# A change to a kernel

A Trainium2 kernel in raw Bass. Each change is traced through the code before it is run; then its result is given, and at the end why.

## The inputs

From the reference program:

~~~python
D_MODEL = 1024
BATCH = 1
SEQ = 256
DEPTH = 1
N_MEM = 256
HEAD_DIM = 64
FOX_HEADS = D_MODEL // HEAD_DIM
FOX_W = FOX_HEADS * HEAD_DIM
SB_HEADS = D_MODEL // HEAD_DIM
SB_W = SB_HEADS * HEAD_DIM
LRU_W = D_MODEL
LRU_BLOCKS = D_MODEL // HEAD_DIM
LRU_BW = LRU_W // LRU_BLOCKS
LRU_CONV = 4
LRU_C = 8.0
MEM_HEADS = 4
MEM_HD = D_MODEL // MEM_HEADS
MEM_W = MEM_HEADS * MEM_HD
N_BRANCH = 4
BRANCH_W = D_MODEL
D_FF = ((8 * D_MODEL // 3 + 255) // 256) * 256
FFN_CONV = 3
Q_BLOCK = 128
EPS = 1e-6
N_IN = 3 * FOX_W + FOX_HEADS + 2 * LRU_W + 3 * SB_W + MEM_W + N_BRANCH * D_MODEL
DEPTH_2 = 2
GRID_W = 64
CTX_LEN = 256
BRANCH_W_2 = 512
NA_HEADS = 8
NA_DH = BRANCH_W_2 // NA_HEADS
NA_WIN_R = 8
NA_WIN_C = 16
DA_HEADS = 4
DA_DH = 64
DA_VD = 2 * DA_DH
DA_QK = DA_HEADS * 2 * DA_DH
GM_GROUPS = 4
GM_CHUNK = 128
GM_GW = BRANCH_W_2 // GM_GROUPS
N_BRANCH_2 = 3
N_EXPERTS = 16
EC_CAPACITY = 2
EXPERT_FF = 1024
ROPE_THETA = 10000.0
ROPE_AXIS = DA_DH // 2
N_MOD = 6
def setup_inputs(seed=0):
    out = dict(first_inputs(seed))
    for name, value in second_inputs(seed + 1).items():
        if name != "x":
            out[name + "_2"] = value
    return out
def setup_inputs(seed=0):
    import zlib
    import numpy as np
    out = dict(_drawn_inputs(seed))
    spreads = {}
    factors = {'attn_norm_g': 5.416,
     'mem_norm_g': 8.0,
     'fox_q_norm_g': 8.0,
     'fox_k_norm_g': 8.0,
     'lru_conv_b': 4.619,
     'lru_b_a': 21.411,
     'lru_b_x': 8.0,
     'mem_q_norm_g': 8.0,
     'mem_k_norm_g': 8.0,
     'b_gate': 8.0,
     'ffn_norm_g': 4.198,
     'ffn_conv_b': 8.0,
     'g_norm1_2': 3.32,
     'g_norm2_2': 4.277,
     'na_rpb_2': 25.742,
     'da_lam_q1_2': 7.172,
     'da_lam_k1_2': 8.0,
     'da_lam_q2_2': 5.335,
     'da_lam_k2_2': 43.196,
     'da_subln_g_2': 25.078,
     'gm_ln_g_2': 5.86,
     'gm_ln_b_2': 8.0,
     'gm_b_s_2': 3.535}
    for name, (base, spread) in spreads.items():
        noise = np.random.default_rng([zlib.crc32(name.encode()), seed]).standard_normal(out[name].shape)
        drawn = base * np.exp(spread * noise) if base else spread * noise
        out[name] = jnp.asarray(drawn.astype(out[name].dtype))
    for name, factor in factors.items():
        out[name] = (out[name] * factor).astype(out[name].dtype)
    return out
~~~

## The kernel

This version passes the check below. Parts that the changes do not touch are left out, as marked.

~~~python
from contextlib import ExitStack, contextmanager
import numpy as np
import concourse.bass as bass
from concourse import mybir
F32 = mybir.dt.float32
F32R = mybir.dt.float32r
ACT = mybir.ActivationFunctionType
ALU = mybir.AluOpType
AX = mybir.AxisListType
P = 128
D = 1024
DC = D // P
T = 256
TT = T // P
HD = 64
HEADS = D // HD
FF = 2816
FC = FF // P
LAYERS = 2
BW = 512
BC = BW // P
NA_HEADS = BW // HD
EXPERTS = 16
CAP = 2 * T // EXPERTS
MODC = 6 * DC
GRID = 64
# ... lines 27 to 35 stand in the diff
WK_WORDS = 20736
CONSTS = {}
_at = 0
for _name, _n in (("ident", P), ("tri", P), ("ones", P), ("swap", P), ("causal", 2 * T),
                  ("sb_add", 2 * T), ("sb_neg", 2 * T), ("cos", T), ("sin", T), ("before", 2 * T),
                  ("slots", CAP), ("head_sum", DC * 16), ("row_sum", 4 * 16)):
    CONSTS[_name] = (_at, _at + _n)
    _at += _n
N_CONST = _at
PAR1 = {}
_at = 0
for _name, _n in (("attn_g", DC), ("mem_g", DC), ("ffn_g", DC), ("fox_q_g", 1), ("fox_k_g", 1),
                  ("mem_q_g", 2), ("mem_k_g", 2), ("conv_w", 4 * DC), ("conv_b", DC), ("b_a", DC),
                  ("b_x", DC), ("lam", DC), ("b_gate", 4 * DC), ("ffn_w", 3 * FC), ("ffn_b", FC),
                  ("b_forget", 1), ("w_forget", DC * 16)):
    PAR1[_name] = (_at, _at + _n)
    _at += _n
N_PAR1 = _at
PAR2 = {}
_at = 0
for _name, _n in (("b_ada", MODC), ("g1", DC), ("g2", DC), ("subln", 1), ("b_s", 4), ("lam_q", 2),
                  ("lam_k", 2), ("w_router", DC * 16), ("g_final", DC), ("c", DC * 2)):
    PAR2[_name] = (_at, _at + _n)
    _at += _n
N_PAR2 = _at
N_PAR = max(N_PAR1, N_PAR2)
# ... lines 62 to 74 stand in the diff
    RAW[_lo + LAYER_PIECES - EXPERTS * EXPERT_PIECES:_lo + LAYER_PIECES] = True
RAW_BEFORE = np.concatenate([[0], np.cumsum(RAW)])
assert ADA_PIECES % 8 == 0 and EXPERT_PIECES % 8 == 0
class Cursor:
    def __init__(self, who):
        self.who = who
        self.p = 0
        self.s = 0
        self.g = 0
        self.i = None
        self.pieces_per = 0
        self.banks_per = 0
        self.rounds = {}
        self.stage = 0
    def base(self, kind):
        return self.rounds.get(kind, 0)
    def add(self, kind, n):
        self.rounds[kind] = self.base(kind) + n
    def piece_use(self, piece, k=0, unit=1, period=4):
        v = unit * (piece // period + k)
        return v if self.i is None else v + self.i * (unit * (self.pieces_per // period))
    def split_use(self, piece, k=0):
        v = (piece - int(RAW_BEFORE[piece])) // 4 + k
        return v if self.i is None else v + self.i * (self.pieces_per // 4)
    def bank(self):
        return self.g % NB
    def bank_use(self, k=0):
        v = self.g // NB + k
        return v if self.i is None else v + self.i * self.banks_per
def one(i):
    return slice(i, i + 1) if isinstance(i, int) else bass.ds(i, 1)
def span(i, n):
    return slice(i * n, i * n + n) if isinstance(i, int) else bass.ds(i * n, n)
def build(nc, a, out):
    ctx = ExitStack()
    with ctx:
        sb = lambda name, shape: ctx.enter_context(nc.sbuf_tensor(name, shape, F32))
        sem = lambda name: ctx.enter_context(nc.semaphore(name))
        with ExitStack() as place:
            ring = place.enter_context(nc.sbuf_tensor("ring", [P, R, WORDS], F32))
            WK = place.enter_context(nc.sbuf_tensor("WK", [P, WK_WORDS], F32))
        ring_lo = ctx.enter_context(nc.sbuf_tensor("ring_lo", [P, R, WORDS], F32R))
        WKR = ctx.enter_context(nc.sbuf_tensor("WKR", [P, WK_WORDS], F32R))
        piece_hi = ctx.enter_context(nc.sbuf_tensor("piece_hi", [P, 4, PIECE], F32R))
        A = ctx.enter_context(nc.sbuf_tensor("A", [P, 2, DC, 2 * T], F32R))
        AH, AL = A[:, 0], A[:, 1]
        XT = sb("XT", [P, DC, 2 * T])
        const = sb("const", [P, N_CONST])
        sel = sb("sel", [16, 16, P])
        head_sel = sb("head_sel", [16, DC, P])
        par = sb("par", [P, N_PAR])
        MOD = sb("MOD", [P, MODC, 2])
        gmod = sb("gmod", [P, DC, 2])
        small = sb("small", [P, 64])
        rowst = sb("rowst", [16, 2 * T])
        ps = ctx.enter_context(nc.psum_tensor("ps", [P, 8, 512], F32))
        def cst(name):
            lo, hi = CONSTS[name]
            return const[:, lo:hi]
        def p1(name, c=0, n=1):
            lo = PAR1[name][0] + c
            return par[:, lo:lo + n]
        def p2(name, c=0, n=1):
            lo = PAR2[name][0] + c
            return par[:, lo:lo + n]
        ident = cst("ident")
        ones = cst("ones")
        def wk(at, *shape):
            n = int(np.prod(shape))
            v = WK[:, at:at + n]
            if len(shape) == 1:
                return v
            names = "abcd"[:len(shape)]
            return v.rearrange(f"p ({' '.join(names)}) -> p {' '.join(names)}",
                               **{x: s for x, s in zip(names[1:], shape[1:])})
        def f32(x):
            return x.bitcast(F32)
        landed = [sem(f"landed{s}") for s in range(R)]
        hi_done = [sem(f"hi_done{j}") for j in range(4)]
        lo_done = [sem(f"lo_done{j}") for j in range(4)]
        piece_used = [sem(f"piece_used{j}") for j in range(4)]
        bank_full = [sem(f"bank_full{b}") for b in range(NB)]
        bank_free = [sem(f"bank_free{b}") for b in range(NB)]
        stage_done = sem("stage_done")
        loads = sem("loads")
        first_loads = sem("first_loads")
        const_load = sem("const_load")
        stored = sem("stored")
        act_step = sem("act_step")
        dve_step = sem("dve_step")
        pool_step = sem("pool_step")
        att_scores = sem("att_scores")
        att_nmax = sem("att_nmax")
        att_read = sem("att_read")
        att_exp = sem("att_exp")
        att_probs = sem("att_probs")
        att_turned = sem("att_turned")
        att_copied = sem("att_copied")
        att_y = sem("att_y")
        att_saved = sem("att_saved")
        sb_y = sem("sb_y")
        sb_saved = sem("sb_saved")
        sb_z = sem("sb_z")
        sb_abs = sem("sb_abs")
        sb_ln = sem("sb_ln")
        sb_l = sem("sb_l")
        sb_incl = sem("sb_incl")
        sb_logw = sem("sb_logw")
        sb_w = sem("sb_w")
        norm_sq = sem("norm_sq")
        norm_sd = sem("norm_sd")
        norm_r = sem("norm_r")
        x_hi = sem("x_hi")
        x_lo = sem("x_lo")
        y_hi = sem("y_hi")
        y_lo = sem("y_lo")
        moe_h = sem("moe_h")
        moe_g = sem("moe_g")
        moe_silu = sem("moe_silu")
        moe_hid = sem("moe_hid")
        moe_turned = sem("moe_turned")
        moe_copied = sem("moe_copied")
        moe_y = sem("moe_y")
        moe_saved = [sem(f"moe_saved{h}") for h in range(2)]
        lam_prod = sem("lam_prod")
        lru_xc = sem("lru_xc")
        lru_ri = sem("lru_ri")
        lru_gates = sem("lru_gates")
        lru_a = sem("lru_a")
        lru_om = sem("lru_om")
        lru_root = sem("lru_root")
        fox_z = sem("fox_z")
        fox_e = sem("fox_e")
        fox_cum = sem("fox_cum")
        rope_r = sem("rope_r")
        raw_gates = sem("raw_gates")
        silu_c = sem("silu_c")
        split_c = sem("split_c")
        normed = sem("normed")
        ln_var = sem("ln_var")
        ln_sd = sem("ln_sd")
        ln_done = sem("ln_done")
        aff_logits = sem("aff_logits")
        aff_exp = sem("aff_exp")
        affinities = sem("affinities")
        h2_hi = sem("h2_hi")
        h2_lo = sem("h2_lo")
        onehot = sem("onehot")
        no_context = sem("no_context")
        conv_done = sem("conv_done")
        silu_done = sem("silu_done")
        gate_used = sem("gate_used")
        looped = [att_scores, att_nmax, att_read, att_exp, att_probs, att_turned, att_copied,
                  att_y, att_saved, sb_y, sb_saved, sb_z, sb_abs, sb_ln, sb_l,
                  sb_incl, sb_logw, sb_w]
        class Steps:
            def __init__(self, eng, sem):
                self.eng, self.sem, self.n, self.i, self.per = eng, sem, 0, None, 0
            def __call__(self, ins):
                ins.then_inc(self.sem, 1)
                self.n += 1
# ... lines 236 to 242 stand in the diff
                if steps:
                    steps.i, steps.per, s0 = i, steps_per, steps.n
                yield i
            assert cur.p - p0 == pieces and cur.g - g0 == banks, (cur.p - p0, cur.g - g0)
            if steps:
                assert steps.n - s0 == steps_per, steps.n - s0
                steps.n += steps_per * (n - 1)
                steps.i = None
            cur.p += pieces * (n - 1)
            cur.s = cur.p + ahead
            cur.g += banks * (n - 1)
            cur.i = None
        def barrier(eng, cur):
            eng.drain().then_inc(stage_done, 1)
# ... lines 257 to 270 stand in the diff
            cur.s += 1
        def next_piece(eng, cur, n=1):
            for _ in range(n):
                cur.p += 1
                if RAW[cur.s]:
                    cur.s += 1
                    continue
                if cur.who == "act":
                    split_hi(eng, cur)
# ... lines 280 to 288 stand in the diff
            ins.then_inc(piece_used[(cur.p - 1) % 4], 1)
        def past_raw(eng, cur, n):
            cur.p += n
            while cur.s < cur.p + AHEAD:
                if RAW[cur.s]:
                    cur.s += 1
                elif cur.who == "act":
                    split_hi(eng, cur)
# ... lines 297 to 303 stand in the diff
        def three(out_, l, r, first, last):
            nc.tensor.matmul(out_, l[0], r[0], start=first, stop=False)
            nc.tensor.matmul(out_, l[0], r[1], start=False, stop=False)
            return nc.tensor.matmul(out_, l[1], r[0], start=False, stop=last)
        def bank_parts(pe, cur, parts, turn=False):
            b = cur.bank()
            if cur.g >= NB:
                pe.wait_ge(bank_free[b], cur.bank_use())
            for rows, at, n, pairs in parts:
                for k, (l, r) in enumerate(pairs):
                    if turn:
                        last = nc.tensor.transpose(ps[0:rows, b, at:at + n], l, r)
                    else:
                        last = nc.tensor.matmul(ps[0:rows, b, at:at + n], l, r,
                                                start=(k == 0), stop=(k == len(pairs) - 1))
            last.then_inc(bank_full[b], 1)
            cur.g += 1
        def read_bank(eng, cur, mine, op, piece=False):
            b = cur.bank()
            if mine:
                eng.wait_ge(bank_full[b], cur.bank_use(1))
                if piece:
                    eng.sem_inc(piece_used[cur.p % 4], 1)
                op(ps[:, b, :]).then_inc(bank_free[b], 1)
            cur.g += 1
            if piece:
                next_piece(eng, cur)
        def skip_fm(eng, cur, banks, kc=DC):
            for j in range(banks):
                read_bank(eng, cur, False, None, piece=(kc == DC or j % 2 == 1))
        def fm_banks(pe, cur, moving, n, banks, kc=DC, ready=None):
            for c in range(banks):
                b = cur.bank()
                if cur.g >= NB:
                    pe.wait_ge(bank_free[b], cur.bank_use())
                for k in range(kc):
                    block = c * kc + k
                    if block % 8 == 0:
                        hi, lo = piece_of(pe, cur)
                    if ready and c == 0:
                        ready(k)
                    at = slice(block % 8 * P, (block % 8 + 1) * P)
                    last = three(ps[:, b, 0:n], (hi[:, at], lo[:, at]), moving(k), k == 0, k == kc - 1)
                    if block % 8 == 7 and k < kc - 1:
                        last.then_inc(piece_used[(cur.p - 1) % 4], 1)
                last.then_inc(bank_full[b], 1)
                cur.g += 1
        def in_a(c0=0):
            return lambda n: lambda k: (AH[:, k, c0:c0 + n], AL[:, k, c0:c0 + n])
        def tm_tile(pe, cur, t0, tt):
            banks = [(cur.g + m) % NB for m in range(tt)]
            for j in range(4):
                hi, lo = piece_of(pe, cur)
                for m in range(tt):
                    if j == 0 and cur.g + m >= NB:
                        pe.wait_ge(bank_free[banks[m]], (cur.g + m) // NB)
                    tok = slice(t0 + m * P, t0 + (m + 1) * P)
                    for q in range(2):
                        k, w = 2 * j + q, slice(q * 512, q * 512 + 512)
                        last = three(ps[:, banks[m], :], (AH[:, k, tok], AL[:, k, tok]), (hi[:, w], lo[:, w]),
                                     k == 0, k == DC - 1)
                    if j == 3:
                        last.then_inc(bank_full[banks[m]], 1)
                if j < 3:
                    last.then_inc(piece_used[(cur.p - 1) % 4], 1)
            cur.g += tt
        def copies(eng, who, cur, dst, banks, n, scale=1.0, func=None, tm=False):
            if tm:
                next_piece(eng, cur, 3)
            for j in range(banks):
                def op(bank, j=j):
                    if who == "act":
                        return nc.scalar.activation(dst(j), bank[:, 0:n], func or ACT.Copy, scale=scale)
                    return nc.vector.tensor_scalar(dst(j), bank[:, 0:n], scale, None, ALU.mult)
                mine = who == "act" if func or j % 2 == 0 else who == "dve"
                read_bank(eng, cur, mine, op, piece=not tm or j == banks - 1)
        def split_x_act(act, cur, groups):
            for src_, hi in groups:
# ... lines 382 to 416 left out
        def att_pe(pe, cur, at):
            nk, n = at["nk"], at["n"]
            kc = nk // P
# ... lines 420 to 434 left out
            def turn(r):
                t = t_of(r, nk)
                pe.wait_ge(att_probs, CREDIT + base + r + 1)
                for j, heads in enumerate(chunks):
                    pe.wait_ge(att_copied, CREDIT + cbase + r * len(chunks) + j)
                    col = 0
                    for a in heads:
                        for k in range(kc):
# ... lines 443 to 468 left out
        def att_act(act, cur, steps, at):
            nk, n = at["nk"], at["n"]
            kc = nk // P
# ... lines 472 to 485 left out
            def copy(r):
                for j, heads in enumerate(chunks):
                    act.wait_ge(att_turned, CREDIT + cbase + r * len(chunks) + j + 1)
                    act.wait_ge(att_y, CREDIT + base + r)
                    words = len(heads) * kc * T
                    if words == 1024 and kc == 4:
# ... lines 492 to 553 left out
        def pair_att(n, nk, q, q0, k, k0, v, v0, y, y0, bias=None, diff=False):
            kc = nk // P
# ... lines 556 to 558 left out
            def pv(r):
                if diff:
                    return [(0, slice(0, P), 0, [(v[:, v0 + k_, r * P:(r + 1) * P], pt_all[:, 0, k_, :])
                                                 for k_ in range(kc)])]
                return [(a, slice(64 * a, 64 * a + 64), 0,
                         [(v[:, v0 + k_, r * P + 64 * a:r * P + 64 * a + 64], pt_all[:, a, k_, :])
                          for k_ in range(kc)]) for a in range(2)]
# ... lines 566 to 591 left out
        def main_norm_pe(pe, cur, n, split=True):
            b = cur.bank()
            if cur.g >= NB:
# ... lines 595 to 602 left out
        def main_norm_act(act, cur, steps, n, shift=None, split=True):
# ... lines 604 to 607 left out
            act.wait_ge(bank_free[g % NB], g // NB + 1)
# ... lines 609 to 624 left out
        def main_norm_dve(dve, cur, steps, n, gain, shift=None, split=True):
# ... lines 626 to 662 left out
        def head_norm_pe(pe, cur, h, between=lambda: None):
# ... lines 664 to 678 left out
        def head_norm_act(act, cur, steps, h, after_squares=lambda: None, between=lambda: None):
# ... lines 680 to 688 left out
        def qk_written(eng, cur, behind=0):
            for g in (cur.g - behind - 2, cur.g - behind - 1):
                eng.wait_ge(bank_free[g % NB], g // NB + 1)
        def head_norm_dve(dve, cur, steps, h, between=lambda: None):
# ... lines 693 to 716 left out
        def qk_pe(pe, cur, kq=0, kk=0, ready=None):
            fm_banks(pe, cur, in_a(kq)(T), T, DC, ready=ready)
            fm_banks(pe, cur, in_a(kk)(T), T, DC)
        def v_pe(pe, cur, kv=0):
            for _ in range(2):
                tm_tile(pe, cur, kv, TT)
        def qk_read(eng, who, cur, q_scale=1.0):
# ... lines 724 to 737 left out
        def forget_dve(dve, cur, steps):
# ... lines 739 to 741 left out
            dve.wait_ge(bank_free[(cur.g - 1) % NB], (cur.g - 1) // NB + 1)
# ... lines 743 to 834 left out
            flat = lambda x: x.rearrange("p a k t -> p (a k t)")
            for r in range(-1, SB_ROUNDS):
                if r + 1 < SB_ROUNDS:
                    L, z = SB_L[(r + 1) % 2], z_ps[(r + 1) % 2]
                    dve.wait_ge(sb_y, CREDIT + r - 2)
                    dve.wait_ge(sb_abs, CREDIT + r + 2)
                    steps(nc.vector.tensor_tensor(SB_Z[(r + 1) % 4], z, add, ALU.add))
                if r >= 0:
                    Z = SB_Z[r % 4]
                    dve.wait_ge(sb_incl, CREDIT + r + 1)
                    nc.vector.tensor_tensor(Z, Z, incl_ps, ALU.add).then_inc(sb_logw, 1)
                if r + 1 < SB_ROUNDS:
                    dve.wait_ge(sb_ln, CREDIT + r + 2)
                    dve.wait_ge(sb_incl, CREDIT + r)
                    steps(nc.vector.scalar_tensor_tensor(flat(L), flat(z), 0.0, flat(SB_LN[(r + 1) % 2]), ALU.max,
                                                         ALU.add))
                    nc.vector.tensor_tensor(L, L, neg, ALU.mult).then_inc(sb_l, 1)
        LX, LG, LXC, LR, LI, LA = (wk(2048 * j, DC, T) for j in range(6))
        LW = wk(18688, 2, DC, P)
        LY = YT[:, 1]
        sp8 = small[:, 16:24]
        def lru_pe(pe, cur):
            pe.wait_ge(loads, 16 * LOADS["lru_w"])
            for c in range(DC):
                pe.wait_ge(lru_xc, c + 1)
                bank_parts(pe, cur, [(P, g * T, T, [(LW[:, g, c, :], LXC[:, c, :])]) for g in range(2)])
        def lru_start_act(act, cur, steps):
            tmp = small[:, 24:32]
            steps(nc.scalar.activation(tmp, p1("lam", 0, DC), ACT.Abs))
            steps(nc.scalar.activation(tmp, tmp, ACT.Exp, scale=-1.0))
            nc.scalar.activation(tmp, tmp, ACT.Ln, bias=1.0).then_inc(lru_ri, 1)
        def lru_act(act, cur, steps):
            for c in range(DC):
                def op(bank, c=c):
                    nc.scalar.activation(LR[:, c, :], bank[:, 0:T], ACT.Sigmoid, bias=p1("b_a", c))
                    return nc.scalar.activation(LI[:, c, :], bank[:, T:2 * T], ACT.Sigmoid, bias=p1("b_x", c))
                read_bank(act, cur, True, op)
            act.drain().then_inc(lru_gates, 1)
            act.wait_ge(lru_om, 1)
            nc.scalar.activation(LA[:, :, :], LR[:, :, :], ACT.Exp).then_inc(lru_a, 1)
            steps(nc.scalar.activation(LR[:, :, :], LR[:, :, :], ACT.Tanh, scale=-1.0))
            act.drain().then_inc(lru_a, 1)
            act.wait_ge(lru_om, 2)
            nc.scalar.activation(LR[:, :, :], LR[:, :, :], ACT.Sqrt).then_inc(lru_root, 1)
        def lru_start_dve(dve, cur, steps):
            nlm = small[:, 32:40]
            steps(nc.vector.tensor_scalar(nlm, p1("lam", 0, DC), -1.0, 0.0, ALU.mult, ALU.max))
            dve.wait_ge(lru_ri, 1)
            steps(nc.vector.tensor_tensor(sp8, nlm, small[:, 24:32], ALU.add))
            steps(nc.vector.tensor_scalar(sp8, sp8, -LRU_C, None, ALU.mult))
        def lru_conv_dve(dve, cur, steps, g, c):
            dve.wait_ge(bank_free[g % NB], g // NB + 1)
            steps(nc.vector.tensor_scalar(LXC[:, c, :], LX[:, c, :], p1("conv_w", 3 * DC + c),
                                          p1("conv_b", c), ALU.mult, ALU.add))
            for j in range(1, 4):
                ins = nc.vector.scalar_tensor_tensor(
                    LXC[:, c, j:T], LX[:, c, 0:T - j], p1("conv_w", (3 - j) * DC + c), LXC[:, c, j:T],
                    ALU.mult, ALU.add)
                if j < 3:
                    steps(ins)
            ins.then_inc(lru_xc, 1)
        def lru_dve(dve, cur, steps):
            skip_banks(cur, DC)
            dve.wait_ge(lru_gates, 1)
            for c in range(DC):
                ins = nc.vector.tensor_scalar(LR[:, c, :], LR[:, c, :], sp8[:, c:c + 1], None, ALU.mult)
            ins.then_inc(lru_om, 1)
            dve.wait_ge(lru_xc, DC)
            steps(nc.vector.tensor_tensor(LI[:, :, :], LI[:, :, :], LXC[:, :, :], ALU.mult))
            dve.wait_ge(lru_a, 2)
            steps(nc.vector.tensor_tensor(LXC[:, :, :], LA[:, :, :], LA[:, :, :], ALU.mult))
            flat = lambda x: x.rearrange("p a t -> p (a t)")
            nc.vector.scalar_tensor_tensor(flat(LR), flat(LXC), 1.0, flat(LR), ALU.add, ALU.mult)\
                .then_inc(lru_om, 1)
            dve.wait_ge(lru_root, 1)
            steps(nc.vector.tensor_tensor(LI[:, :, :], LI[:, :, :], LR[:, :, :], ALU.mult))
            for c in range(DC):
                ins = nc.vector.tensor_tensor_scan(LXC[:, c, :], LA[:, c, :], LI[:, c, :], 0.0, ALU.mult, ALU.add)
# ... lines 913 to 919 stand in the diff
                for i in range(branches):
                    one_branch(i)
        def y_split(kc, n):
            v = WKR[:, 6400:6400 + 4096].rearrange("p (s k t) -> p s k t", s=2, k=kc)
            return v[:, 0, :, 0:n], v[:, 1, :, 0:n]
        def merge_pe(pe, cur, branches, kc, n):
            yh, yl = y_split(kc, n)
            def one_branch(i):
                for h in range(2):
                    fm_banks(pe, cur, in_a()(n), n, 4)
                    if h == 0:
                        pe.wait_ge(y_lo, cur.base("y") + 1 + i)
                    fm_banks(pe, cur, lambda k: (yh[:, k, :], yl[:, k, :]), n, 4, kc)
            merge_loop(pe, cur, branches, kc, one_branch)
            cur.add("y", branches)
        def merge_act(act, cur, branches, kc, n, y, bias):
            yh, _ = y_split(kc, n)
            def one_branch(i):
                for h in range(2):
                    act.wait_ge(gate_used, cur.base("merge") + 1 + h + i * 2)
                    if h == 0:
                        nc.scalar.activation(yh, y[:, one(i), :, 0:n].squeeze(1), ACT.Copy).then_inc(y_hi, 1)
                    for j in range(4):
                        def op(bank, j=j):
                            b = {} if bias is None else {"bias": bias(i, 4 * h + j)}
                            return nc.scalar.activation(GATE[:, j, 0:n], bank[:, 0:n], ACT.Sigmoid, **b)
                        read_bank(act, cur, True, op, piece=True)
                    skip_fm(act, cur, 4, kc)
            merge_loop(act, cur, branches, kc, one_branch)
            cur.add("merge", 2 * branches + 1)
        def merge_dve(dve, cur, steps, branches, kc, n, y):
            yh, yl = y_split(kc, n)
            steps(nc.vector.memset(MIXT[:, :, 0:n], 0.0))
            dve.drain().then_inc(gate_used, 1)
            cur.add("merge", 1)
            def one_branch(i):
                dve.wait_ge(y_hi, cur.base("y") + 1 + i)
                nc.vector.tensor_tensor(yl, y[:, one(i), :, 0:n].squeeze(1), f32(yh), ALU.subtract).then_inc(y_lo, 1)
                for h in range(2):
                    skip_fm(dve, cur, 4)
                    dve.wait_ge(bank_free[(cur.g - 1) % NB], cur.bank_use(0 if cur.g % NB == 0 else 1))
                    for j in range(4):
                        def op(bank, j=j):
                            steps(nc.vector.tensor_tensor(GATE[:, j, 0:n], GATE[:, j, 0:n], bank[:, 0:n], ALU.mult))
                            m = MIXT[:, 4 * h + j, 0:n]
                            return nc.vector.tensor_tensor(m, m, GATE[:, j, 0:n], ALU.add)
                        read_bank(dve, cur, True, op, piece=(kc == DC or j % 2 == 1))
                    dve.drain().then_inc(gate_used, 1)
            merge_loop(dve, cur, branches, kc, one_branch, steps=steps, per=8)
            cur.add("merge", 2 * branches)
            cur.add("y", branches)
        def out_pe(pe, cur, n):
            def ready(k):
                if k % 4 == 0:
                    pe.wait_ge(x_lo, cur.base("x") + k // 4 + 1)
            fm_banks(pe, cur, in_a()(n), n, DC, ready=ready)
            cur.add("x", 2)
        def out_act(act, cur, n):
            split_x_act(act, cur, [(MIXT[:, c:c + 4, 0:n], AH[:, c:c + 4, 0:n]) for c in (0, 4)])
            skip_fm(act, cur, DC)
        def out_dve(dve, cur, n, gain=None):
            split_x_dve(dve, cur, [(MIXT[:, c:c + 4, 0:n], AH[:, c:c + 4, 0:n], AL[:, c:c + 4, 0:n]) for c in (0, 4)])
            for h in range(2):
                for j in range(4):
                    c = 4 * h + j
                    def op(bank, c=c):
                        if gain is None:
                            return nc.vector.tensor_tensor(XT[:, c, 0:n], XT[:, c, 0:n], bank[:, 0:n], ALU.add)
                        for st in range(n // T):
                            tok = slice(st * T, (st + 1) * T)
                            ins = nc.vector.scalar_tensor_tensor(XT[:, c, tok], bank[:, tok], gain(c, st),
                                                                 XT[:, c, tok], ALU.mult, ALU.add)
                        return ins
                    read_bank(dve, cur, True, op, piece=True)
        FG_RAW = wk(0, 2, T)
        FH = wk(512, FC, T)
        UPS = FC // 2
# ... lines 997 to 1000 left out
        def up_loop(eng, cur, tile_, steps=None, per=0):
            with loop(eng, cur, 2, pieces=16, banks=16, steps=steps, steps_per=4 * per) as i:
# ... lines 1003 to 1015 left out
        def up_dve(dve, cur, steps):
# ... lines 1017 to 1019 left out
            def tile_(n):
# ... lines 1021 to 1025 left out
                for j in range(2):
# ... lines 1027 to 1037 left out
                    dve.wait_ge(bank_full[g % NB], cur.bank_use(1 + g // NB - cur.g // NB))
                    dve.sem_inc(piece_used[cur.p % 4], 1)
# ... lines 1040 to 1074 left out
        def ada_pe(pe, cur):
            pe.wait_ge(split_c, cur.base("ada") + 1)
            filled = []
            def product(g):
                b = cur.bank()
                if cur.g >= NB:
# ... lines 1081 to 1113 left out
        def ada_dve(dve, cur, steps, layer):
            nc.vector.memset(CS[:, :, :], 0.0).then_inc(silu_c, 1)
            dve.wait_ge(loads, 16 * LOADS["par"][layer])
            pieces = ADA_PIECES // 3
            def rows(g):
                cur.p += pieces
                dve.wait_ge(bank_full[cur.bank()], cur.bank_use(1))
                dve.sem_inc(piece_used[(cur.p - 1) % 4], 1)
# ... lines 1122 to 1141 left out
        def proj2_pe(pe, cur, nq, ready=None, between=lambda: None):
# ... lines 1143 to 1146 left out
        def proj2_read(eng, who, cur, nq, between=lambda: None):
# ... lines 1148 to 1159 left out
        def rope_pe(pe, cur):
            assert NB == 2 * BC
# ... lines 1162 to 1185 left out
        def lam_dve(dve, cur, steps, lam_init, g):
            dve.wait_ge(bank_free[g % NB], g // NB + 1)
# ... lines 1188 to 1218 left out
        def gmlp_mix_pe(pe, cur, tt, layer):
# ... lines 1220 to 1223 left out
            for m in range(tt):
                g = cur.g - tt
                pe.wait_ge(bank_free[g % NB], g // NB + 1)
# ... lines 1227 to 1254 left out
        def route_pe(pe, cur, st):
# ... lines 1256 to 1266 left out
            pe.wait_ge(bank_free[g % NB], g // NB + 1)
# ... lines 1268 to 1282 left out
        def route_act(act, cur, steps, st):
# ... lines 1284 to 1292 left out
            for m in range(tt):
                if m == 0:
                    act.wait_ge(bank_free[(cur.g - 1) % NB], (cur.g - 1) // NB + 1)
# ... lines 1296 to 1315 left out
        def route_dve(dve, cur, steps, st):
# ... lines 1317 to 1321 left out
            dve.wait_ge(bank_full[g % NB], g // NB + 1)
            lg = ps[:, g % NB, 0:16 * tt].rearrange("p (m e) -> p m e", m=tt)
# ... lines 1324 to 1333 left out
            for e in range(EXPERTS):
                if e >= 2:
                    dve.wait_ge(bank_free[(cur.g - 2) % NB], (cur.g - 2) // NB + 1)
# ... lines 1337 to 1349 left out
            dve.wait_ge(bank_free[(cur.g - 1) % NB], (cur.g - 1) // NB + 1)
# ... lines 1351 to 1362 left out
            for b in range(NB):
                last = cur.g - 1 - (cur.g - 1 - b) % NB
                dve.wait_ge(bank_full[b], last // NB + 1)
# ... lines 1366 to 1418 left out
        def experts_act(act, cur, st):
# ... lines 1420 to 1424 left out
                ins.then_inc(moe_saved[1], 1)
            for e in range(EXPERTS):
                n = e0 + e
                act.wait_ge(moe_h, n + 1)
                act.sem_inc(piece_used[(p0 + 24 * e + 7) % 4], 1)
                if n >= 1:
                    act.wait_ge(moe_hid, n)
                nc.scalar.activation(SG, ps[:, 2 * (e % 2), :], ACT.Silu).then_inc(moe_silu, 1)
                if e > 0:
                    save(e - 1)
                act.wait_ge(moe_turned, n + 1)
                if n >= 1:
                    act.wait_ge(moe_y, n)
                nc.scalar.activation(HIDT, ps[:, 4 + e % 2, :].rearrange("p (c s) -> p c s", c=4), ACT.Copy).then_inc(moe_copied, 1)
            save(EXPERTS - 1)
            past_raw(act, cur, EXPERTS * EXPERT_PIECES)
            cur.add("moe", EXPERTS)
        def experts_dve(dve, cur, st):
            e0, p0 = cur.base("moe"), cur.p
            def save(e):
                dve.wait_ge(moe_y, e0 + e + 1)
                dve.sem_inc(piece_used[(p0 + 24 * e + 23) % 4], 1)
                for s in range(st):
                    ins = save_expert(e, s, 0, nc.vector.tensor_copy)
                ins.then_inc(moe_saved[0], 1)
            for e in range(EXPERTS):
                n = e0 + e
                if e > 0:
                    save(e - 1)
                dve.wait_ge(moe_g, n + 1)
                dve.sem_inc(piece_used[(p0 + 24 * e + 15) % 4], 1)
                dve.wait_ge(moe_silu, n + 1)
                if n >= 2:
                    dve.wait_ge(moe_turned, n - 1)
                nc.vector.tensor_tensor(HID[:, e % 2, :], SG, ps[:, 2 * (e % 2) + 1, :], ALU.mult).then_inc(moe_hid, 1)
            save(EXPERTS - 1)
            past_raw(dve, cur, EXPERTS * EXPERT_PIECES)
            cur.add("moe", EXPERTS)
        def scatter_pe(pe, cur, st):
            for c in range(DC):
                bank_parts(pe, cur, [(P, s * T, T, [(YE[:, s, g, c * P:(c + 1) * P], GT[:, s, g, :]) for g in range(4)])
                                     for s in range(st)])
        def scatter_dve(dve, cur, st):
            for c in range(DC):
                def op(bank, c=c):
                    for s in range(st):
                        tok = slice(s * T, (s + 1) * T)
                        ins = nc.vector.scalar_tensor_tensor(XT[:, c, tok], bank[:, tok], MOD[:, 5 * DC + c, s:s + 1],
                                                             XT[:, c, tok], ALU.mult, ALU.add)
                    return ins
                read_bank(dve, cur, True, op)
        OUT = wk(8192, TT, D)
        def turn_out_pe(pe, cur):
            for m in range(TT):
                for h in range(2):
                    bank_parts(pe, cur, [(P, c * P, P, [(HF[:, 4 * h + c, m * P:(m + 1) * P], ident)])
                                         for c in range(4)], turn=True)
        def turn_out_act(act, cur):
            for m in range(TT):
                for h in range(2):
                    read_bank(act, cur, True, lambda bank, m=m, h=h: nc.scalar.activation(
                        OUT[:, m, h * 512:(h + 1) * 512], bank, ACT.Copy))
        LOADS = {"start": 3, "cum_out": 4, "cum_in": 5, "lru_w": 6}
        LOADS["par"] = [8 + 5 * l for l in range(LAYERS)]
        LOADS["nab"] = [LOADS["par"][l] + 1 for l in range(LAYERS)]
        LOADS["ln"] = [LOADS["par"][l] + 4 for l in range(LAYERS)]
        block = ctx.enter_context(nc.Block())
        ended = []
        @block.sync
        def _(sp):
            def load(t, j):
                sp.dma_start(ring[:, j, :], a["stream"][one(t)].rearrange("a p w -> (a p) w")).then_inc(landed[j], 16)
            sp.dma_start(const[:, 0:P], a["const"][:, 0:P]).then_inc(first_loads, 16)
            sp.dma_start(XIN_TM[:, 0:2, :], a["x"].rearrange("a (m p) d -> p (a m) d", p=P)).then_inc(first_loads, 16)
            sp.dma_start(XIN_TM[:, 2:4, :], a["mem"].rearrange("a (m p) d -> p (a m) d", p=P)).then_inc(first_loads, 16)
            sp.dma_start(const[:, P:], a["const"][:, P:]).then_inc(const_load, 16)
            for j in range(R):
# ... lines 1502 to 1514 stand in the diff
            cur = Cursor("pe")
            pe.wait_ge(first_loads, 16 * 3)
            turn_in_pe(pe, cur, XIN_TM, range(4))
            barrier(pe, cur)
            main_norm_pe(pe, cur, 2 * T)
            qk_pe(pe, cur, ready=norm_ready(pe, cur, 2 * T))
            forget_pe(pe, cur)
            head_norm_pe(pe, cur, fox_norm, between=lambda: v_pe(pe, cur))
            barrier(pe, cur)
            att_pe(pe, cur, fox)
            barrier(pe, cur)
            fm_banks(pe, cur, in_a()(T), T, 2 * DC)
            lru_pe(pe, cur)
            barrier(pe, cur)
            qk_pe(pe, cur)
            v_pe(pe, cur)
            barrier(pe, cur)
            sb_pe(pe, cur)
            barrier(pe, cur)
            qk_pe(pe, cur, 0, T)
            head_norm_pe(pe, cur, mem_norm, between=lambda: v_pe(pe, cur, T))
            barrier(pe, cur)
            att_pe(pe, cur, mem_att)
            barrier(pe, cur)
            merge_pe(pe, cur, 4, DC, T)
            barrier(pe, cur)
            out_pe(pe, cur, T)
            barrier(pe, cur)
            main_norm_pe(pe, cur, T)
            norm_ready(pe, cur, T)(DC - 1)
            up_pe(pe, cur)
            barrier(pe, cur)
            down_pe(pe, cur)
            barrier(pe, cur)
            pe.wait_ge(loads, 16 * LOADS["par"][0])
            turn_in_pe(pe, cur, CTX_TM, range(2))
            for layer in range(LAYERS):
                n = T if layer == LAYERS - 1 else 2 * T
                ada_pe(pe, cur)
                barrier(pe, cur)
                main_norm_pe(pe, cur, 2 * T)
                proj2_pe(pe, cur, n, ready=norm_ready(pe, cur, 2 * T))
                barrier(pe, cur)
                att_pe(pe, cur, na_x)
                barrier(pe, cur)
                if n > T:
                    att_pe(pe, cur, na_ctx)
                    barrier(pe, cur)
                proj2_pe(pe, cur, n, between=lambda: (rope_pe(pe, cur), lam_pe(pe, cur)))
                barrier(pe, cur)
                att_pe(pe, cur, da_x)
                barrier(pe, cur)
                if n > T:
                    att_pe(pe, cur, da_ctx)
                    barrier(pe, cur)
                head_norm_pe(pe, cur, da_norm(n, 0.0), between=lambda: tm_tile(pe, cur, 0, n // P))
                tm_tile(pe, cur, 0, n // P)
                barrier(pe, cur)
                gmlp_mix_pe(pe, cur, n // P, layer)
                barrier(pe, cur)
                merge_pe(pe, cur, 3, BC, n)
                barrier(pe, cur)
                out_pe(pe, cur, n)
                barrier(pe, cur)
                main_norm_pe(pe, cur, n, split=False)
                barrier(pe, cur)
                route_pe(pe, cur, n // T)
                barrier(pe, cur)
                experts_pe(pe, cur, n // T)
                barrier(pe, cur)
                scatter_pe(pe, cur, n // T)
                barrier(pe, cur)
            main_norm_pe(pe, cur, T, split=False)
            barrier(pe, cur)
            turn_out_pe(pe, cur)
            barrier(pe, cur)
            ended.append((cur.stage, cur.p, cur.g))
        @block.scalar
        def _(act):
# ... lines 1594 to 1603 left out
            act.wait_ge(bank_full[(cur.g - 1) % NB], (cur.g - 1) // NB + 1)
# ... lines 1605 to 1682 left out
        def _(dve):
# ... lines 1684 to 1778 left out
            assert len(set(ended)) == 1, ended
        @block.gpsimd
        def _(pool):
# ... lines 1782 to 1810 left out
            for layer in range(LAYERS):
                n = T if layer == LAYERS - 1 else 2 * T
                assert n_loads == LOADS["par"][layer], (n_loads, layer)
# ... lines 1814 to 1845 left out
            assert cur.stage == ended[0][0], (cur.stage, ended)
# ... lines 1847 to 1850 left out
def _stream(x):
# ... lines 1852 to 1886 left out
        for at, f in ((4, fm), (0, fm), (1, tm), (5, fm), (2, fm), (3, tm), (6, tm), (7, tm)):
# ... lines 1888 to 1897 left out
    assert sum(w.shape[1] for w in parts) == STREAM_WORDS, (sum(w.shape[1] for w in parts), STREAM_WORDS)
    stream = np.zeros((N_SLOTS, P, WORDS), np.float32)
    at = 0
    for w in parts:
        while w.shape[1]:
            n = min(WORDS - at % WORDS, w.shape[1])
            stream[at // WORDS, :, at % WORDS:at % WORDS + n] = w[:, :n]
# ... lines 1905 to 2005 left out
~~~

## The check

Each version is built for the chip and then run in the instruction-level simulator with its race detector on. The run must end, and the outputs must be finite and agree with the reference within bounds. A version can fail by a data race, a semaphore race, a deadlock, NaN or inf, wrong values, a read of memory that it has not written, or a refusal by the build. The simulator fills memory that was never written with NaN and refuses most reads of bytes that still belong to an earlier tile.

## Change 1, to the kernel above

~~~diff
--- before.py
+++ after.py
@@ -27,9 +27,10 @@
 EPS = 1e-6
 NEG = -1e30
 LRU_C = 8.0
-R = 4
+R = 8
 PIECE = 1024
-WORDS = 2 * PIECE
+PER_SLOT = 1
+WORDS = PER_SLOT * PIECE
 AHEAD = 3
 NB = 8
 CREDIT = 4
@@ -62,13 +63,14 @@
 TILE = DC * 512
 STREAM_WORDS = (6 + 4 + 6 + 6 + 16 + 2 + FC // 2) * TILE + FC * D \
     + LAYERS * ((12 + 8) * TILE + 3 * 2 * (TILE + BC * 512) + (2 + 6 * EXPERTS) * TILE)
-N_SLOTS = STREAM_WORDS // WORDS + 2
+N_SLOTS = STREAM_WORDS // WORDS
 assert STREAM_WORDS % WORDS == 0
 ADA_PIECES = 12 * TILE // PIECE
 EXPERT_PIECES = 6 * TILE // PIECE
 PIECES = STREAM_WORDS // PIECE
 LAYER_PIECES = (PIECES - ((6 + 4 + 6 + 6 + 16 + 2 + FC // 2) * TILE + FC * D) // PIECE) // LAYERS
 RAW = np.zeros(PIECES + 64, bool)
+RAW[PIECES:] = True
 for _l in range(LAYERS):
     _lo = PIECES - (LAYERS - _l) * LAYER_PIECES
     RAW[_lo:_lo + ADA_PIECES] = True
@@ -236,7 +238,7 @@
                 self.eng.wait_ge(self.sem, self.n if self.i is None else self.n + self.i * self.per)
         @contextmanager
         def loop(eng, cur, n, pieces=0, banks=0, steps=None, steps_per=0):
-            assert pieces % (2 * R) == 0 and banks % NB == 0
+            assert pieces % (PER_SLOT * R) == 0 and banks % NB == 0
             p0, g0, ahead = cur.p, cur.g, cur.s - cur.p
             with eng.Fori(0, n) as i:
                 cur.i, cur.pieces_per, cur.banks_per = i, pieces, banks // NB
@@ -257,14 +259,14 @@
             cur.stage += 1
             eng.wait_ge(stage_done, 4 * cur.stage)
         def split_hi(act, cur):
-            j, slot, at = cur.s % 4, cur.s // 2 % R, cur.s % 2 * PIECE
-            act.wait_ge(landed[slot], cur.piece_use(cur.s, 1, 16, 2 * R))
+            j, slot, at = cur.s % 4, cur.s // PER_SLOT % R, cur.s % PER_SLOT * PIECE
+            act.wait_ge(landed[slot], cur.piece_use(cur.s, 1, 16, PER_SLOT * R))
             if cur.s >= 4:
                 act.wait_ge(piece_used[j], cur.piece_use(cur.s))
             nc.scalar.activation(piece_hi[:, j, :], ring[:, slot, at:at + PIECE], ACT.Copy).then_inc(hi_done[j], 1)
             cur.s += 1
         def split_lo(dve, cur):
-            j, slot, at = cur.s % 4, cur.s // 2 % R, cur.s % 2 * PIECE
+            j, slot, at = cur.s % 4, cur.s // PER_SLOT % R, cur.s % PER_SLOT * PIECE
             dve.wait_ge(hi_done[j], cur.split_use(cur.s, 1))
             nc.vector.tensor_tensor(ring_lo[:, slot, at:at + PIECE], ring[:, slot, at:at + PIECE],
                                     f32(piece_hi[:, j, :]), ALU.subtract).then_inc(lo_done[j], 1)
@@ -280,9 +282,9 @@
                 if cur.who == "dve":
                     split_lo(eng, cur)
         def raw_piece(pe, cur):
-            slot, at = cur.p // 2 % R, cur.p % 2 * PIECE
+            slot, at = cur.p // PER_SLOT % R, cur.p % PER_SLOT * PIECE
             assert RAW[cur.p]
-            pe.wait_ge(landed[slot], 16 * (cur.p // (2 * R) + 1))
+            pe.wait_ge(landed[slot], 16 * (cur.p // (PER_SLOT * R) + 1))
             cur.p += 1
             return ring[:, slot, at:at + PIECE]
         def raw_used(ins, cur):
@@ -297,7 +299,7 @@
                 else:
                     split_lo(eng, cur)
         def piece_of(pe, cur):
-            j, slot, at = cur.p % 4, cur.p // 2 % R, cur.p % 2 * PIECE
+            j, slot, at = cur.p % 4, cur.p // PER_SLOT % R, cur.p % PER_SLOT * PIECE
             pe.wait_ge(lo_done[j], cur.split_use(cur.p, 1))
             cur.p += 1
             return piece_hi[:, j, :], ring_lo[:, slot, at:at + PIECE]
@@ -913,7 +915,7 @@
             steps(ins)
             steps(nc.vector.tensor_tensor(LY, LXC[:, :, :], LG[:, :, :], ALU.mult))
         def merge_loop(eng, cur, branches, kc, one_branch, steps=None, per=0):
-            if 2 * (4 + kc // 2) % (2 * R) == 0:
+            if 2 * (4 + kc // 2) % (PER_SLOT * R) == 0:
                 with loop(eng, cur, branches, pieces=2 * (4 + kc // 2), banks=16, steps=steps, steps_per=per) as i:
                     one_branch(i)
             else:
@@ -1502,13 +1504,13 @@
                 load(j, j)
             with sp.Fori(0, N_SLOTS // R - 1) as i:
                 for j in range(R):
-                    q = 2 * j + 1
-                    sp.wait_ge(piece_used[q % 4], i * 2 + (q // 4 + 1))
+                    q = PER_SLOT * j + PER_SLOT - 1
+                    sp.wait_ge(piece_used[q % 4], i * (PER_SLOT * R // 4) + (q // 4 + 1))
                     load(i * R + (R + j), j)
             turns = N_SLOTS // R - 1
             for j in range(N_SLOTS % R):
-                q = 2 * j + 1
-                sp.wait_ge(piece_used[q % 4], turns * 2 + q // 4 + 1)
+                q = PER_SLOT * j + PER_SLOT - 1
+                sp.wait_ge(piece_used[q % 4], turns * (PER_SLOT * R // 4) + q // 4 + 1)
                 load(R * (turns + 1) + j, j)
         @block.tensor
         def _(pe):
~~~

### Trace

1. The diff, hunk by hunk.
 - Constants: `R` goes 4 to 8, `PER_SLOT = 1` is new, and `WORDS` goes 2048 to 1024. The shapes of `ring` and `ring_lo` and the count of `landed` follow.
 - `N_SLOTS` loses its `+ 2`, and `RAW[PIECES:] = True` marks the 64 entries past the stream.
 - `loop`: the assertion on `pieces`.
 - `split_hi`, `split_lo`: slot, offset, and the wait on `landed`.
 - `raw_piece`, `piece_of`: the same on the tensor side.
 - `merge_loop`: the condition for a hardware loop.
 - Sync queue: which `piece_used` semaphore is awaited, its value, and the tail.

2. Space. `ring` was 4 x 2048 x 4 = 32768 bytes per partition and is now 8 x 1024 x 4 = 32768. `ring_lo` matches it. Both live in `[P, R, WORDS]`; `ring` and `WK` are opened inside `place`, which closes before `ring_lo` and `WKR` are allocated, so `ring_lo` may share the bytes of `ring`. Does any such alias shift? Old byte offset of piece p: (p // 2 % 4) x 2048 + (p % 2) x 1024 words. New: (p % 8) x 1024 words. For p = 5: 2 x 2048 + 1024 = 5120 against 5 x 1024 = 5120. For p = 13 both are 5120. The addresses are identical, so every engine access is at the bytes it had.

3. Semaphores. `landed` grows by four. The printed list holds roughly 120, and the Trainium skill's overview gives 256 per core. No shortage is indicated.

4. Stream size. `TILE` = 4096, `FC` = 22. The first part is 51 x 4096 + 22528 = 231424 words = 226 pieces. A layer is 81920 + 36864 + 401408 = 520192 words = 508 pieces. Total 226 + 1016 = 1242 pieces, so `N_SLOTS` = 1242 and the divisibility assertion holds. `_stream` fills `stream[at // WORDS, :, at % WORDS:...]`, which adapts to both constants.

5. Sync loads. The prologue loads t = 0 to 7. The loop makes 1242 // 8 - 1 = 154 trips. Trip 0 loads 8 to 15, a middle trip 77 loads 624 to 631, and trip 153 loads 1232 to 1239. The tail is 1242 % 8 = 2 loads with `turns` = 154: 8 x 155 + 0 and + 1 = 1240, 1241. Count: 8 + 1232 + 2 = 1242. No index reaches 1242.

6. Is each overwrite guarded? The load of piece 8i + 8 + j replaces piece 8i + j. The wait is `piece_used[j % 4]` at 2i + j // 4 + 1. Piece 8i + j is number (8i + j) // 4 + 1 = 2i + j // 4 + 1 on that semaphore. Samples: i = 0, j = 5 gives semaphore 1 at 2 (pieces 1 and 5); i = 77, j = 6 gives semaphore 2 at 156, and piece 622 is 622 // 4 + 1 = 156. The tail's j = 0 gives 309, and 1232 // 4 + 1 = 309. The arithmetic is exact.

7. Waits on landing. `piece_use(cur.s, 1, 16, 8)` is 16 x (s // 8 + 1) before and after, since `PER_SLOT * R` = 8 = the old 2 x 4. Slot s % 8 receives its (k + 1)-th load for piece 8k + slot. Piece 13 waits for `landed[5]` at 32, the second load of slot 5. Two loads on one `landed` are never in flight together, because the second needs the first's piece used, and a use follows `hi_done` or the raw wait. This meets the DMA page's warning about shared completion semaphores in the Trainium skill.

8. Even pieces now guard loads; previously only odd ones did. Is the increment of an even piece placed after its last read? In `fm_banks` with kc = 8 the reader increments after `bank_full`, after all eight blocks. With kc = 4, one piece spans two banks and `j % 2 == 1` selects the second. In `tm_tile`, j < 3 increments on the last matmul of the last m, and j = 3 waits for the last bank. Matmuls complete in program order per the tensor page, so each increment covers all reads of its piece.

9. Can the newly awaited semaphores 0 and 2 be met by disordered increments? Pieces p and p + 4 can be released by different engines. For a split piece p + 4, `split_hi` first waits for `piece_used[j]` to count p, and the matmuls and any release of p + 4 follow it. That orders them. At transitions into raw pieces (226, 350, 734, 858) a `barrier` stands between the users.

10. Inside raw pieces that guard is absent. The experts start at 350 or 858, both 2 modulo 4. The scalar and vector releases are for offsets 7, 15, 23: (2 + 7) % 4 = 1, likewise 1 for the others. Adaptation releases at `(cur.p - 1) % 4`, first 241 % 4 = 1. So the mixed increments all fall on semaphore 1, which the old queue already awaited at the same values. Semaphores 0, 2 and 3 get tensor increments there through `raw_used`. The exact placement in `experts_pe` and `ada_pe` is left out; `split_hi` needs the totals to be complete.

11. Past the end. `past_raw` on the last layer sets p = 1242 and runs s up to 1245. `RAW[1242:1306]` is true, so s advances without a split, and no piece beyond 1241 is read. Earlier entries and `RAW_BEFORE` below 1242 do not change, so `split_use` is the same for every real piece. After the last experts only norm, scatter and turn-out follow, which take no piece.

12. Loops. The `loop` assertion is modulo 8 as before: `up_loop` has 16. `merge_loop` with kc = 8 has 16 and loops; with kc = 4 it has 12 and unrolls. Static slots s % 8 are valid across trips.

13. Could the finer waits block? The sync queue waits for pieces in order, and consumers take them in order, holding at most 3 ahead of eight slots. Loading piece 8 now needs only piece 0 rather than piece 1, so the condition is weaker for even pieces and equal for odd. No cycle arises.

14. Forecast. The riskiest new access is the load into an even slot issued before its odd neighbour is used. It is closed by `sp.wait_ge(piece_used[q % 4], i * (PER_SLOT * R // 4) + (q // 4 + 1))`, exact by step 6. The remainder of doubt is the unprinted release placement for even raw pieces. A pass is expected.

Verdict before the run: it passes the check (chance of passing: 88 in 100).

### Result

The version passed the check. It also gave the right result on a Trainium2 chip.

## Why change 1 passed

A near version deadlocked:

~~~text
DeadlockException: Deadlock detected!
simulate(): machine quiescent with 6 timeline(s) still parked — deadlock:
  The program has branches, so an instruction said to be still to come may never run.
  Core 0: ACT is stuck at I-15763 (EventSemaphore, just before kernel.py:265): landed4 (Sem104) is 2480 and must be >= 2496. Everything found on this core that adds to it has run; SP I-116 (DMACopy, kernel.py:1497) is the last in program order.
  Core 0: SP is stuck at I-19761 (EventSemaphore, just after kernel.py:1497): barrier_Pool_Activation_PE_DVE_SP_release (Sem97) is 0 and must be >= 1. PL I-19764 (EventSemaphore) would add 4, but comes 6 instructions after I-19743, where PL is stuck.
[cut]
~~~

From that version to this one:

~~~diff
--- before.py
+++ after.py
@@ -64,5 +64,5 @@
 STREAM_WORDS = (6 + 4 + 6 + 6 + 16 + 2 + FC // 2) * TILE + FC * D \
     + LAYERS * ((12 + 8) * TILE + 3 * 2 * (TILE + BC * 512) + (2 + 6 * EXPERTS) * TILE)
-N_SLOTS = STREAM_WORDS // WORDS + 2
+N_SLOTS = STREAM_WORDS // WORDS
 assert STREAM_WORDS % WORDS == 0
 ADA_PIECES = 12 * TILE // PIECE
@@ -71,4 +71,5 @@
 LAYER_PIECES = (PIECES - ((6 + 4 + 6 + 6 + 16 + 2 + FC // 2) * TILE + FC * D) // PIECE) // LAYERS
 RAW = np.zeros(PIECES + 64, bool)
+RAW[PIECES:] = True
 for _l in range(LAYERS):
     _lo = PIECES - (LAYERS - _l) * LAYER_PIECES
~~~

The easiest place to break is the end of the stream, where the split runs `AHEAD = 3` pieces in front. After the last experts `past_raw` sets `cur.p` to 1242 and moves `cur.s` while it is below 1245, so pieces 1242, 1243 and 1244 must be loaded or skipped.

With 2048-word slots, `N_SLOTS = STREAM_WORDS // WORDS + 2` gave 623 slots, or 1246 pieces, which covered them. With `WORDS = PER_SLOT * PIECE` the same `+ 2` gives 1244 slots, whose last piece is 1243.

The near version kept that form and lacked `RAW[PIECES:] = True`. Its ACT waited for `landed4` at 2496 = 16 x 156, which is piece 1244 (1244 // 8 + 1 = 156). The message shows 2480 = 16 x 155, reached with piece 1236, and says that everything found that adds to it has run. SP had passed its last load and was parked at the end barrier.

Here `RAW[PIECES:] = True` makes `past_raw` advance `cur.s` without a split, so `N_SLOTS` = 1242 suffices. The sync loads stay exact through `q = PER_SLOT * j + PER_SLOT - 1` and its wait value. The deciding rule comes from the code and the message: a wait needs an increment that some load issues.

The trace in hindsight. The forecast was right. Step 11 decided it: it takes `cur.s` to 1245 and finds the entries past 1241 marked raw; step 5 shows the loads stop at 1241. Step 3 is false in "roughly 120": the printed semaphores number 106, four of them new, which leaves its conclusion standing. The other numbers recount correctly. Step 10 rested on left-out lines of `experts_pe` and `ada_pe`, and its "`split_hi` needs the totals to be complete" is inference. The result settles that doubt for the simulator's race detector; the chip run shows a right result only. Step 14 named the even-slot load as the riskiest access, but the near version broke at the tail, which the trace had closed in step 11.

To carry over. When a ring's slot size changes in a kernel that splits pieces ahead of use, recount in pieces what a constant such as `+ 2` slots covered, and check that each piece the look-ahead reaches past the end is either loaded or skipped.
